# A change to a kernel

A Trainium2 kernel in Tile for eight cores. Each change is traced through the code before it is run; then its result is given, and at the end why.

## The inputs

From the reference program:

~~~python
D_MODEL = 1024
BATCH = 1
SEQ = 512
DEPTH = 2
GRID_W = 64
CTX_LEN = 256
N_MIXERS = 2
EPS = 1e-6
D_RNN = D_MODEL
RG_BLOCKS = 8
RG_BW = D_RNN // RG_BLOCKS
CONV_W = 4
LRU_C = 8.0
HEAD_DIM = 128
N_HEADS = D_MODEL // HEAD_DIM
N_KV = 2
GROUPS = N_HEADS // N_KV
Q_BLOCK = 128
ROPE_THETA = 10000.0
ROPE_AXIS_DIM = HEAD_DIM // 2
ROPE_NFREQ = ROPE_AXIS_DIM // 2
D_FF = 2816
N_EXPERTS = 8
TOP_K = 2
D_FF_EXPERT = 3584
MOE_BLOCK = 128
N_A = (DEPTH + 1) // 2
N_B = DEPTH // 2
N_DENSE = (DEPTH + 1) // 2
N_MOE = DEPTH // 2
kernel_name = "hybrid_rglru_gqa_moe_diffusion_block"
~~~

The reference program's inputs, by name, type and shape, before any split over the cores:

~~~text
x: bfloat16 [1, 512, 1024]
c: bfloat16 [1, 1024]
ctx: bfloat16 [1, 256, 1024]
c_ctx: bfloat16 [1024]
ada_w: bfloat16 [2, 1024, 6144]
ada_b: bfloat16 [2, 6144]
norm1_g: bfloat16 [2, 1024]
norm2_g: bfloat16 [2, 1024]
rg_w_in: bfloat16 [1, 1024, 2048]
rg_conv_w: bfloat16 [1, 4, 1024]
rg_conv_b: bfloat16 [1, 1024]
rg_w_a: bfloat16 [1, 2, 8, 128, 128]
rg_b_a: bfloat16 [1, 2, 1024]
rg_w_i: bfloat16 [1, 2, 8, 128, 128]
rg_b_i: bfloat16 [1, 2, 1024]
rg_lam: bfloat16 [1, 2, 1024]
rg_w_out: bfloat16 [1, 1024, 1024]
attn_w_qkv: bfloat16 [1, 1024, 1536]
attn_q_g: bfloat16 [1, 128]
attn_k_g: bfloat16 [1, 128]
attn_w_o: bfloat16 [1, 1024, 1024]
ffn_w1: bfloat16 [1, 1024, 2816]
ffn_w3: bfloat16 [1, 1024, 2816]
ffn_w2: bfloat16 [1, 2816, 1024]
moe_router: bfloat16 [1, 1024, 8]
moe_w1: bfloat16 [1, 8, 1024, 3584]
moe_w3: bfloat16 [1, 8, 1024, 3584]
moe_w2: bfloat16 [1, 8, 3584, 1024]
final_g: bfloat16 [1024]
~~~

## The kernel

This version passes the check below. Parts that the changes do not touch are left out, as marked.

~~~python
import ml_dtypes
import numpy as np
import concourse.bass as bass
import concourse.tile as tile
from concourse import mybir
BF = mybir.dt.bfloat16
F16 = mybir.dt.float16
F32 = mybir.dt.float32
I32 = mybir.dt.int32
AF = mybir.ActivationFunctionType
OP = mybir.AluOpType
AX = mybir.AxisListType
G8 = [list(range(8))]
EIGHT = ("core_a", "core_b", "hbm")
EPS = 1e-6
PREFETCH_DEPTH = 3
def input_shard_spec():
    return {
        "c": (None, EIGHT),
        "c_ctx": (EIGHT,),
        "ada_w": (None, EIGHT, None),
        "rg_conv_w": (None, None, EIGHT),
# ... lines 23 to 64 left out
_TAP = None
def kernel(tc, ins, outs):
    nc = tc.nc
    ins = {k: v[tuple(slice(None) for _ in v.shape)] for k, v in ins.items()}
    out = outs[0][:, :, :]
    V, S, T, P, Y = nc.vector, nc.scalar, nc.tensor, nc.gpsimd, nc.sync
# ... lines 71 to 75 left out
    def XS():
        st = ExitStack()
        stacks.append(st)
        return st
    es = ExitStack()
    def pool(name, bufs=1, stack=None, **kw):
        return (stack or es).enter_context(tc.tile_pool(name=name, bufs=bufs, reuse_waits="tile", **kw))
# ... lines 83 to 107 left out
    ET = mybir.EngineType
    NLE, GELU, SILU = "natural_log_exp_and_others", "gelu_apprx_tanh_and_others", "silu_and_others"
    S.preload_act_table_set(NLE)
    wq = []
    def wload(dst, src):
        i = Y.dma_start(out=dst, in_=src)
        ins_ = i.ins
        if len(wq) >= PREFETCH_DEPTH:
            tc.add_manual_dep(
                ins_, wq[-PREFETCH_DEPTH].name,
                mybir.DependencyInfo(mybir.DependencyClass.Sync, mybir.DependencyReason.DATA),
                reason="weight stream depth",
            )
        wq.append(ins_)
    try:
# ... lines 123 to 125 left out
        iof = res.tile([128, 1024], F16, name="iof")
        P.iota(iof[:], pattern=[[1, 1024]], base=0, channel_multiplier=0, allow_small_or_imprecise_dtypes=True)
        if _TAP:
            tapp = pool("tapp")
            tapb = tapp.tile([128, 768], F32, name="tapb")
            tapb2 = tapp.tile([128, 1536], BF, name="tapb2")
        w13p = pool("w13p")
# ... lines 133 to 138 left out
        cc = cst.tile([128, 2], BF, name="cc")
        Y.dma_start(out=cc[:, 0:1], in_=ins["c"].rearrange("o p -> p o"))
        S.dma_start(out=cc[:, 1:2], in_=ins["c_ctx"].rearrange("(p o) -> p o", o=1))
        adaV = rgp.tile([128, 8192], BF, name="adaV", tag="V")
        adaA, adaB = adaV[:, 0:2048], adaV[:, 2048:6144]
        Y.dma_start(out=adaA, in_=ins["ada_w"][0, :, 0:2048])
        sh = cst.tile([128, 3 * 128 + 24], BF, name="sh")
        Y.dma_start(out=sh[:], in_=t_shared[:, :])
        ident, rot, upper = sh[:, 0:128], sh[:, 128:256], sh[:, 256:384]
        tokc, ecol = sh[:, 384:392].rearrange("p (c q) -> p c q", c=4), sh[:, 392:408].rearrange("p (e c) -> p e c", e=4)
        prow = cst.tile([128, 2, 128], BF, name="prow")
        V.memset(prow[:], 0.0)
        xin = rgp.tile([128, 6, 1024], BF, name="xin", tag="X")
# ... lines 152 to 156 left out
        win = rgp.tile([128, 8, 2, 128], BF, name="win", tag="W")
        ones = cst.tile([128, 128], BF, name="ones")
        V.memset(ones[:], 1.0)
        epsc = cst.tile([128, 3], F32, name="epsc")
# ... lines 161 to 163 left out
        epsc = cst.tile([128, 3], F32, name="epsc")
# ... lines 165 to 171 left out
        th = cst.tile([128, 2], F32, name="th")
        sil = cst.tile([128, 4], F32, name="sil")
# ... lines 174 to 178 left out
        silb = cst.tile([128, 4], BF, name="silb")
# ... lines 180 to 182 left out
        def allgather(dst, src, pat):
            with tc.collective(replica_groups=G8, shared_outs=[dst], sems=1) as ccx:
                (recv,) = ccx.sems
                inc = ccx.remote_dma_broadcast_einops(dst, src, remote_sem=recv, repeat=pat)
                ccx.wait_inc(recv, inc, acquire=[dst])
        def alltoall(dst, src, pat):
            with tc.collective(replica_groups=G8, shared_outs=[dst], sems=1) as ccx:
                (recv,) = ccx.sems
                inc = ccx.remote_dma_broadcast_einops(dst, src, remote_sem=recv, rearrange=pat)
                ccx.wait_inc(recv, inc, acquire=[dst])
        def ada_cols(src, n, dst):
            pt = ps0.tile([128, 48, 4], F32, name="adaps", tag="adaps")
            for j in range(n):
                T.matmul(pt[:, j, :], lhsT=src[:, j * 128 : (j + 1) * 128], rhs=silb[:], start=True, stop=True)
            V.tensor_copy(dst, pt[:, 0:n, 0:2])
            return V.tensor_tensor(dst, in0=dst, in1=pt[:, 0:n, 2:4], op=OP.add)
        pa = act.tile([128, 16, 2], F32, name="pa")
        pa_done = ada_cols(adaA, 16, pa[:])
        modA = cst.tile([128, 16, 2], F32, name="modA")
        ga = act.tile([128, 8, 16, 2], F32, name="ga")
        allgather(ga[:], pa[:], "R p j c -> S p R j c")
        for h in range(2):
# ... lines 205 to 208 left out
            tc.add_manual_dep(wi.ins, pa_done.ins.name, mybir.DependencyInfo(mybir.DependencyClass.Sync, mybir.DependencyReason.DATA), reason="behind the first partial modulation")
# ... lines 210 to 218 left out
        wgate = rgp.tile([128, 4, 128], BF, name="wgate")
        Y.dma_start(out=wgate[:, 0:2, :], in_=ins["rg_w_a"][0].rearrange("d o c f -> c (d o) f"))
        Y.dma_start(out=wgate[:, 2:4, :], in_=ins["rg_w_i"][0].rearrange("d o c f -> c (d o) f"))
        xown = act.tile([96, 1024], BF, name="xown")
        Y.dma_start(out=xown[0:64, :], in_=ins["x"][0][bass.ds(pid * 64, 64), :])
        Y.dma_start(out=xown[64:96, :], in_=ins["ctx"][0][bass.ds(pid * 32, 32), :])
        core = cst.tile([128, 200], F32, name="core")
# ... lines 226 to 229 left out
        adaC = rgp.tile([128, 6144], BF, name="adaC", tag="Z")
        for q in range(6):
            wload(adaC[:, q * 1024 : (q + 1) * 1024], ins["ada_w"][1, :, q * 1024 : (q + 1) * 1024])
        pcol = cst.tile([128, 2, 128], F32, name="pcol")
        def param_cols(q):
            pt = ps0.tile([128, 128], BF, name="ptp", tag="adaps")
            T.transpose(pt[:], prow[:, q, :], ident)
            V.tensor_copy(pcol[:, q, :], pt[:])
# ... lines 238 to 244 left out
        ss = act.tile([128, 6], F32, name="ss")
        rstd = act.tile([128, 6], F32, name="rstd")
        hT = rgp.tile([128, 8, 768], BF, name="hT", tag="Y")
        junk = rgp.tile([128, 2, 1024], BF, name="junk", tag="junk")
        A1 = cst.tile([128, 8, 2], F32, name="A1")
        def x_stats(q):
            for t in (2 * q, 2 * q + 1):
                if t % 2 and q < 2:
                    V.scalar_tensor_tensor(junk[:, 1, :], in0=xin[:, t, :], scalar=1.0, in1=xin[:, t, :], op0=OP.mult, op1=OP.mult, accum_out=ss[:, t : t + 1])
                else:
                    S.activation(junk[:, 0, :], xin[:, t, :], AF.Square, accum_out=ss[:, t : t + 1])
            p2 = slice(2 * q, 2 * q + 2)
            S.activation(rstd[:, p2], ss[:, p2], AF.Ln, scale=1.0 / 1024, bias=epsc[:, 0:1])
            S.activation(rstd[:, p2], rstd[:, p2], AF.Exp, scale=-0.5)
        xtps = {}
        rsb = rgp.tile([128, 768], F32, name="rsb", tag="rsb")
        def x_transpose(q):
            pts = [psx.tile([128, 4, 256], BF, name=f"xtp{h}", tag=f"xtp{h}") for h in range(2)]
            for h in range(2):
                for t in (2 * q, 2 * q + 1):
                    for k in range(4 * h, 4 * h + 4):
                        T.transpose(pts[h][:, k % 4, (t % 2) * 128 : (t % 2) * 128 + 128], xin[:, t, k * 128 : (k + 1) * 128], ident)
            xtps[q] = pts
        def x_evict(q):
            V.tensor_copy(hT[:, 0:4, q * 256 : (q + 1) * 256], xtps[q][0][:])
            S.copy(hT[:, 4:8, q * 256 : (q + 1) * 256], xtps[q][1][:])
        def x_rstd(q):
            dg = rgp.tile([128, 2, 128], BF, name="dg", tag="dg", bufs=2)
            pt = ps0.tile([128, 256], F32, name="prs", tag="adaps")
            for i in range(2):
                V.tensor_scalar(dg[:, i, :], in0=ident, scalar1=rstd[:, 2 * q + i : 2 * q + i + 1], scalar2=None, op0=OP.mult)
            T.matmul(pt[:], lhsT=ones[:], rhs=dg[:].rearrange("p a b -> p (a b)"), start=True, stop=True)
            S.copy(rsb[:, q * 256 : (q + 1) * 256], pt[:])
        psB = XS()
        ps1 = pool("ps1", bufs=1, stack=psB, space=bass.MemoryType.PSUM)
        xbp = rgp.tile([128, 774], BF, name="xbp")
        P.memset(xbp[:], 0.0)
        gel = rgp.tile([128, 768], BF, name="gel")
        pgb = ps1.tile([128, 1024], F32, name="pgb")
        winm_ = attw.tile([128, 2, 8, 2, 128], BF, name="winm", tag="wqkv")
        winm = [winm_[:, c] for c in range(2)]
        bia = act.tile([128, 2, 2], F32, name="bia")
        def w_modulate(c):
            for k in range(8):
                if k % 2 and c == 0:
                    S.activation(winm[c][:, k], win[:, k], AF.Copy, scale=A1[:, k, c : c + 1])
                else:
                    V.tensor_scalar(winm[c][:, k], in0=win[:, k], scalar1=A1[:, k, c : c + 1], scalar2=None, op0=OP.mult)
        shb = act.tile([128, 8, 4], BF, name="shb")
        shl = act.tile([128, 8, 2], F32, name="shl")
        def shift_split():
            V.tensor_copy(shb[:, :, 0:2], modA[:, 0:8, :])
            V.tensor_tensor(shl[:], in0=modA[:, 0:8, :], in1=shb[:, :, 0:2], op=OP.subtract)
            V.tensor_copy(shb[:, :, 2:4], shl[:])
        def shift_bias():
            pt = ps0.tile([128, 2, 4], F32, name="pbi", tag="adaps")
            for h in range(2):
                for k in range(8):
                    T.matmul(pt[:, h, :], lhsT=win[:, k, h, :], rhs=shb[:, k, :], start=(k == 0), stop=(k == 7))
            V.tensor_copy(bia[:], pt[:, :, 0:2])
            V.tensor_tensor(bia[:], in0=bia[:], in1=pt[:, :, 2:4], op=OP.add)
        def w_in(q):
            w = winm[1 if q == 0 else 0]
            c = 1 if q == 0 else 0
            ts = slice(q * 256, (q + 1) * 256)
            px = ps1.tile([128, 512], F32, name="px", tag="px")
            for k in range(8):
                T.matmul(px[:, 0:256], lhsT=w[:, k, 0, :], rhs=hT[:, k, ts], start=(k == 0), stop=(k == 7))
            if q == 2:
                x_rstd(2)
            for k in range(8):
                T.matmul(pgb[:, 256 + q * 256 : 512 + q * 256], lhsT=w[:, k, 1, :], rhs=hT[:, k, ts], start=(k == 0), stop=(k == 7))
            return px
        def x_in(q, px):
            c = 1 if q == 0 else 0
            ts = slice(q * 256, (q + 1) * 256)
            o = (2, 261, 517)[q]
            V.tensor_tensor(xbp[:, o : o + 256], in0=px[:, 0:256], in1=rsb[:, ts], op=OP.mult)
            V.tensor_scalar(xbp[:, o : o + 256], in0=xbp[:, o : o + 256], scalar1=bia[:, 0, c : c + 1], scalar2=None, op0=OP.add)
        gins = []
        def gate_in(q):
            ts = slice(q * 256, (q + 1) * 256)
            c = 1 if q == 0 else 0
            if q == 0:
                gins.append(rgp.tile([128, 768], F32, name="gin", tag="junk"))
            gin = gins[0]
            V.tensor_tensor(gin[:, ts], in0=pgb[:, 256 + q * 256 : 512 + q * 256], in1=rsb[:, ts], op=OP.mult)
            S.activation(gel[:, ts], gin[:, ts], AF.Gelu_apprx_tanh, bias=bia[:, 1, c : c + 1])
        def warm(n, src, bank):
            for _ in range(n):
                T.matmul(bank, lhsT=ident, rhs=src, start=True, stop=True)
# ... lines 336 to 347 left out
        pd = ps1.tile([128, 512], F32, name="pd", tag="px")
        warm(4, xin[:, 1, 0:512], pd[:])
        shift_split()
        w_modulate(1)
# ... lines 352 to 361 left out
        dgw = rgp.tile([128, 4, 128], BF, name="dgw")
# ... lines 363 to 366 left out
        hb = cst.tile([128, 4], F32, name="hb")
        V.tensor_scalar(hb[:], in0=pcol[:, 1, 13:17], scalar1=0.5, scalar2=None, op0=OP.mult)
        nl = cst.tile([128, 2, 2], F32, name="nl")
# ... lines 370 to 375 left out
        xcb = rgp.tile([128, 768], BF, name="xcb")
        psW = XS()
        psw = pool("psw", bufs=2, stack=psW, side="right", space=bass.MemoryType.PSUM)
        for s0, n, o in ((0, 256, 0), (256, 512, 259)):
            pt = psw.tile([128, 1024], F32, name="pt", tag="pt")
# ... lines 381 to 390 left out
        spn = cst.tile([128, 2, 2], F32, name="spn")
# ... lines 392 to 396 left out
        pb = act.tile([128, 80, 2], F32, name="pb")
        for d in range(2):
            if d == 1:
                ada_cols(adaB, 32, pb[:, 0:32, :])
            gtl = rgp.tile([128, 4, 768], F32, name=f"gt{d}", tag="XY"[d])
            gts.append(gtl)
            for g in range(2):
                pt = psw.tile([128, 1024], F32, name="pt", tag="pt")
# ... lines 405 to 410 left out
        gb = rgp.tile([128, 8, 80, 2], F32, name="gb", tag="Z")
        allgather(gb[:], pb[:], "R p j c -> S p R j c")
        modB = cst.tile([128, 80, 2], F32, name="modB")
# ... lines 414 to 420 left out
        def cols3(name, src):
            t = cst.tile([128, 8, 3], F32, name=name)
            P.tensor_copy(t[:, :, 0:2], src[:, :, 0:1].to_broadcast([128, 8, 2]))
            P.tensor_copy(t[:, :, 2:3], src[:, :, 1:2])
            return t[:].rearrange("p k g -> p (k g)").unsqueeze(2).to_broadcast([128, 24, 32])
        def cols1(src):
            return src[:, :, 0:1].to_broadcast([128, 8, 64])
        def scaled(name, sc, g):
            t = cst.tile([128, 8, 2], F32, name=name)
            P.tensor_scalar(t[:], in0=sc, scalar1=1.0, scalar2=32.0, op0=OP.add, op1=OP.mult)
            P.tensor_tensor(t[:], in0=t[:], in1=g.unsqueeze(2).to_broadcast([128, 8, 2]), op=OP.mult)
            return t
# ... lines 433 to 442 left out
        fin2 = cst.tile([128, 8, 1], F32, name="fin2")
        P.tensor_scalar(fin2[:], in0=fing.unsqueeze(2), scalar1=32.0, scalar2=None, op0=OP.mult)
        F4 = cols1(fin2[:])
        wout = rgp.tile([128, 8, 1024], BF, name="wout", tag="V")
        for q in range(8):
            wload(wout[:, q, :], ins["rg_w_out"][0][q * 128 : (q + 1) * 128, :])
        fw1 = ffw.tile([128, 8, 352], BF, name="fw1")
        fw3 = ffw.tile([128, 8, 352], BF, name="fw3")
        fw2 = ffw.tile([128, 3, 1024], BF, name="fw2")
# ... lines 452 to 457 left out
        wqkv = attw.tile([128, 8, 1536], BF, name="wqkv", tag="wqkv")
        for q in range(8):
            wload(wqkv[:, q, :], ins["attn_w_qkv"][0][q * 128 : (q + 1) * 128, :])
        rt = cst.tile([128, 8, 8], BF, name="rt")
        wload(rt[:], ins["moe_router"][0].rearrange("(k p) e -> p k e", p=128))
        def wload13(pl, e, tag=None):
            t = pl.tile([128, 2, 8, 896], BF, name=f"w13_{e}", tag=tag or f"w13_{e}")
            for k in range(8):
                for q, nm in ((0, "moe_w1"), (1, "moe_w3")):
                    wload(t[:, q, k, :], ins[nm][0, e][k * 128 : (k + 1) * 128, :])
            return t
# ... lines 469 to 474 left out
        def decay(d):
            S.activation(aa[d], tr[d], AF.Exp, scale=spn[:, 0, d : d + 1], bias=spn[:, 0, d : d + 1])
        def decay2(d):
            S.activation(hh[d], tr[d], AF.Exp, scale=spn[:, 1, d : d + 1], bias=spn[:, 1, d : d + 1])
            S.activation(tr2[d], hh[d], AF.Ln, scale=-0.99999994, bias=1.0)
            S.activation(tr2[d], tr2[d], AF.Exp, scale=0.5)
# ... lines 481 to 493 left out
        ysd = rgp.tile([128, 8, 96], BF, name="ysd")
# ... lines 495 to 499 left out
        yr = rgp.tile([128, 8, 96], BF, name="yr")
        alltoall(yr[:], ysd[:], "R p S t -> S p R t")
        def grp(ap, n):
            return ap if n == 64 else ap.rearrange("p k (g t) -> p (k g) t", g=3)
        xT = res.tile([128, 8, 96], F32, name="xT")
        pt = psw.tile([128, 8, 96], BF, name="xto", tag="pt")
# ... lines 506 to 511 left out
        class Norm:
            def __init__(self, n, A, B, pp, wk, eng=P, tag="pss"):
                self.eng = eng
                self.n, self.A, self.B = n, A, B
                self.sq = wk.tile([128, 8, n], BF, name="sq", tag="sq")
                self.xa = wk.tile([128, 8, n], F32, name="xa", tag="xa")
                self.rs = wk.tile([128, n], F32, name="rs", tag="rs")
                self.pss = pp.tile([128, n], F32, name="pss", tag=tag)
            def cols(self, t, a, b):
                return t[:, a:b] if self.n == 64 else t[:, 3 * a : 3 * b]
            def part(self, a, b, xt):
                n = self.n
                S.activation(self.sq[:, a:b], xt, AF.Square)
                self.eng.tensor_tensor(grp(self.xa[:, a:b], n), in0=grp(xt, n), in1=self.cols(self.A, a, b), op=OP.mult)
            def sums(self, a, b):
                for k in range(a, b):
                    T.matmul(self.pss[:], lhsT=ones[:], rhs=self.sq[:, k, :], start=(k == 0), stop=(k == 7))
            def rstd(self):
                S.activation(self.rs[:], self.pss[:], AF.Ln, bias=epsc[:, 1:2])
                S.activation(self.rs[:], self.rs[:], AF.Exp, scale=-0.5)
            def out(self, a, b, dst):
                n = self.n
                rsb = self.rs[:].unsqueeze(1).to_broadcast([128, b - a, n])
                if self.B is None:
                    V.tensor_tensor(dst, in0=self.xa[:, a:b], in1=rsb, op=OP.mult)
                else:
                    V.tensor_tensor(self.xa[:, a:b], in0=self.xa[:, a:b], in1=rsb, op=OP.mult)
                    V.tensor_tensor(grp(dst, n), in0=grp(self.xa[:, a:b], n), in1=self.cols(self.B, a, b), op=OP.add)
# ... lines 540 to 542 left out
        wrm = ps2.tile([128, 512], F32, name="wrm")
        warm(16, ysd[:, :, 64:96], wrm[:, 0:256])
        for hb_ in range(2):
            pt = ps2.tile([128, 4, 96], F32, name=f"po{hb_}")
# ... lines 547 to 550 left out
            tm = act.tile([128, 4, 96], F32, name="tm", tag="tm", bufs=2)
# ... lines 552 to 560 left out
        h2s = [act.tile([128, 2, 96], BF, name=f"h2_{h}") for h in range(4)]
        hall_ = rgp.tile([128, 4, 8, 2, 96], BF, name="hall", tag="X")
# ... lines 563 to 572 left out
        hid = rgp.tile([128, 3, 768], BF, name="hid", tag="W")
        YP = ((0, 4), (4, 6), (6, 8))
        yfs = [rgp.tile([128, 8, b - a, 96], BF, name=f"yfs{a}", tag=t)[:] for (a, b), t in zip(YP, ("Y", "junk", "rsb"))]
        yfr_ = rgp.tile([128, 8 * 768], BF, name="yfr", tag="Z")
        yfr = [yfr_[:, a * 768 : b * 768].rearrange("p (r j t) -> p r j t", r=8, j=b - a) for a, b in YP]
        MS = ((0, 128), (128, 128), (256, 96))
        wrm = ps3.tile([128, 512], F32, name="py", tag="py0")
        warm(12, wout[:, 0, 0:512], wrm[:])
        for hf in range(2):
            pts = {}
            for kh in range(4):
                for mi, (m0, mn) in enumerate(MS):
                    for wi_, w in enumerate((fw1, fw3)):
                        if kh == 0:
                            pts[mi, wi_] = ps3.tile([128, 4, 96], F32, name=f"f{mi}{wi_}", tag=f"f{mi}{wi_}")
                        for k in range(2 * kh, 2 * kh + 2):
                            T.matmul(pts[mi, wi_][0:mn], lhsT=w[:, k, m0 : m0 + mn], rhs=hall[kh][:, hf * 4 : hf * 4 + 4, k - 2 * kh, :], start=(k == 0), stop=(k == 7))
                    if kh == 3:
                        sa = act.tile([128, 4, 96], F32, name="sa", tag="sa", bufs=2)
                        S.activation(sa[0:mn], pts[mi, 0][0:mn], AF.Silu)
                        V.tensor_tensor(hid[0:mn, mi, hf * 384 : (hf + 1) * 384].rearrange("p (s t) -> p s t", s=4), in0=sa[0:mn], in1=pts[mi, 1][0:mn], op=OP.mult)
        PT = ("py0", "py1", "f00", "f01", "f10", "f11", "f20", "f21")
        def ffn_out(pi):
            a, b = YP[pi]
            for j in range(a, b):
                for hf in range(2):
                    pt = ps3.tile([128, 4, 96], F32, name="py", tag=PT[(2 * j + hf) % 8])
                    for mi, (m0, mn) in enumerate(MS):
                        T.matmul(pt[:], lhsT=fw2[0:mn, mi, j * 128 : (j + 1) * 128], rhs=hid[0:mn, mi, hf * 384 : (hf + 1) * 384], start=(mi == 0), stop=(mi == 2))
                    if hf:
                        S.copy(yfs[pi][:, hf * 4 : hf * 4 + 4, j - a, :], pt[:])
                    else:
                        V.tensor_copy(yfs[pi][:, hf * 4 : hf * 4 + 4, j - a, :], pt[:])
# ... lines 606 to 617 left out
        wrm = ps4.tile([128, 512], F32, name="wrm")
        for pi, (a, b) in enumerate(YP):
            pt = ps4.tile([128, b - a, 96], F32, name=f"pf{pi}")
            for r in range(8):
                T.matmul(pt[:], lhsT=ident, rhs=yfr[pi][:, r], start=(r == 0), stop=(r == 7))
            tm = act.tile([128, 4, 96], F32, name="tm", tag="tm", bufs=2)
# ... lines 624 to 626 left out
            if pi:
                nrm.sums(*YP[pi - 1])
                warm(2, wqkv[:, 0, 0:512], wrm[:])
        nrm.sums(6, 8)
        warm(6, wqkv[:, 0, 0:512], wrm[:])
        nrm.rstd()
        tap("x2T", xT[:])
        h3 = act.tile([128, 8, 96], BF, name="h3")
# ... lines 635 to 642 left out
        wo = act.tile([128, 8, 1024], BF, name="wo")
# ... lines 644 to 648 left out
        pqs = [ps6.tile([128, 4, 64], F32, name=f"pq{h}", tag=f"b{h}") for h in range(2)]
        pkv = ps6.tile([128, 2, 512], F32, name="pkv", tag="pS", bufs=2)
        pk = pkv[:, 0, 0:192].rearrange("p (g t) -> p g t", g=2)
        pv = ps6.tile([96, 256], F32, name="pv", tag="b2")[:]
        pkr = ps6.tile([128, 2, 512], F32, name="pkr", tag="pS", bufs=2)
        kkp = [pkr[:, 0, 192 * i : 192 * i + 192].rearrange("p (g t) -> p g t", g=2) for i in range(2)]
        zer = act.tile([128, 512], BF, name="zer")
        V.memset(zer[:], 0.0)
        gq = cst.tile([128, 2], F32, name="gq")
        V.tensor_copy(gq[:, 0:1], pcol[:, 1, 19:20])
        V.tensor_scalar(gq[:, 1:2], in0=pcol[:, 1, 20:21], scalar1=float(128 ** 0.5), scalar2=None, op0=OP.mult)
        class QK:
            def __init__(self, pt, nh, n, gcol, dst, nm):
                self.pt, self.nh, self.n, self.gcol, self.dst, self.nm = pt, nh, n, gcol, dst, nm
                mk = lambda nme, dt: act.tile([128, nh, n], dt, name=nme + nm)
                self.sq, self.rs, self.qn, self.qnb = mk("sq", BF), mk("rs", F32), mk("qn", F32), mk("qnb", BF)
                if nm == "k":
                    self.pss, self.pr = kkp
                else:
                    pss = ps6.tile([128, nh, n], F32, name="pss" + nm, tag="b2")
                    pr = ps6.tile([128, nh, n], F32, name="pr" + nm, tag="b3")
                    self.pss, self.pr = pss[:], pr[:]
            def square(self):
                S.activation(self.sq[:], self.pt, AF.Square)
                T.matmul(self.pss, lhsT=ones[:], rhs=self.sq[:], start=True, stop=True)
            def normed(self):
                S.activation(self.rs[:], self.pss[:], AF.Ln, bias=epsc[:, 2:3])
                S.activation(self.rs[:], self.rs[:], AF.Exp, scale=-0.5)
                V.scalar_tensor_tensor(self.qn[:], in0=self.pt, scalar=self.gcol, in1=self.rs[:], op0=OP.mult, op1=OP.mult)
                V.tensor_copy(self.qnb[:], self.qn[:])
                T.matmul(self.pr, lhsT=rot, rhs=self.qnb[:], start=True, stop=True)
            def cosine(self):
                nh, n = self.nh, self.n
                V.tensor_tensor(self.qn[:], in0=self.qn[:], in1=cosT[:, 0:n].unsqueeze(1).to_broadcast([128, nh, n]), op=OP.mult)
            def rope(self):
                nh, n = self.nh, self.n
                V.tensor_tensor(self.rs[:], in0=self.pr, in1=sinT[:, 0:n].unsqueeze(1).to_broadcast([128, nh, n]), op=OP.mult)
                V.tensor_tensor(self.dst, in0=self.qn[:], in1=self.rs[:], op=OP.add)
        ksb = act.tile([128, 2, 96], BF, name="ksb")
        qsb = act.tile([128, 8, 64], BF, name="qsb")
        vsb = act.tile([96, 256], BF, name="vsb")
        kall = act.tile([128, 8, 2, 96], BF, name="kall")
        vall = act.tile([96, 8, 256], BF, name="vall")
        kk = QK(pk, 2, 96, gq[:, 1:2], ksb[:], "k")
        qq = [QK(pqs[h][:], 4, 64, gq[:, 0:1], qsb[:, 4 * h : 4 * h + 4, :], f"q{h}") for h in range(2)]
        def proj_q(h):
            for k in range(8):
                T.matmul(pqs[h // 4][:, h % 4, :], lhsT=wqkv[:, k, h * 128 : (h + 1) * 128], rhs=h3[:, k, 0:64], start=(k == 0), stop=(k == 7))
# ... lines 697 to 717 left out
        oT = act.tile([128, 8, 64], BF, name="oT")
        pSs, pps = {}, {}
        qq[0].normed()
        qq[1].square()
        warm(4, wqkv[:, 0, 0:512], pkr[:, 1, :])
        qq[0].cosine()
        qq[0].rope()
        def scores(gi):
            pS = ps6.tile([128, 2, 512], F32, name="pS", tag="pS", bufs=2)
            for hf in range(2):
                T.matmul(pS[:, hf, 0:384], lhsT=qsb[:, 2 * gi : 2 * gi + 2, :], rhs=kall[:, hf * 4 : hf * 4 + 4, gi // 2, :], start=True, stop=True)
            pSs[gi] = pS
        def softmax(gi):
            pS = pSs[gi]
            mx = act.tile([128, 1], F32, name="mx", tag="mx", bufs=2)
            V.tensor_reduce(mx[:], in_=pS[:, :, 0:384], axis=AX.XY, op=OP.max, negate=True)
            pp_ = act.tile([128, 2, 384], BF, name="pp_", tag="pp_", bufs=2)
            sm = act.tile([128, 1], F32, name="sm", tag="sm", bufs=2)
            S.activation(pp_[:], pS[:, :, 0:384], AF.Exp, bias=mx[:], accum_out=sm[:])
            pps[gi] = (pp_, sm)
        def normalize(gi):
            pp_, sm = pps[gi]
            V.reciprocal(sm[:], sm[:])
            V.tensor_scalar(pp_[:], in0=pp_[:], scalar1=sm[:], scalar2=None, op0=OP.mult)
        pTs = {}
        def transp(gi):
            ppf = pps[gi][0][:].rearrange("p a b -> p (a b)")
            pT = ps6.tile([96, 8, 128], BF, name="pT", tag="b2" if gi < 2 else "pS", bufs=1 if gi < 2 else 2)
            for r in range(8):
                T.transpose(pT[:, r, :], ppf[:, r * 96 : (r + 1) * 96], ident)
            ptT = act.tile([96, 8, 128], BF, name="ptT", tag="ptT", bufs=2)
            (S.copy if gi == 2 else V.tensor_copy)(ptT[:], pT[:])
            pTs[gi] = ptT
        def pv_(gi):
            g = gi // 2
            for r in range(8):
                T.matmul(po[:, gi, :], lhsT=vall[:, r, g * 128 : (g + 1) * 128], rhs=pTs[gi][:, r, :], start=(r == 0), stop=(r == 7))
            V.tensor_copy(oT[:, 2 * gi : 2 * gi + 2, :].rearrange("p h t -> p (h t)"), po[:, gi, :])
        def w_o(gi):
            for j in range(8):
                for h in (2 * gi, 2 * gi + 1):
                    T.matmul(pw[:, j, :], lhsT=wo[:, h, j * 128 : (j + 1) * 128], rhs=oT[:, h, :], start=False, stop=(h == 7 and j == 7))
# ... lines 760 to 766 left out
        po = ps6.tile([128, 4, 128], F32, name="po", tag="b3")
        pw = ps6.tile([128, 8, 64], F32, name="pw", tag="b0")
        T.matmul(pw[:].rearrange("p a b -> p (a b)"), lhsT=ident, rhs=zer[:], start=True, stop=False)
        fil = ps6.tile([128, 512], F32, name="fil", tag="b1")
        warm(6, wqkv[:, 0, 0:512], fil[:])
        normalize(0)
        scores(2)
        softmax(2)
        warm(2, wqkv[:, 0, 0:512], fil[:])
        transp(0)
        normalize(1)
        scores(3)
        softmax(3)
        warm(3, wqkv[:, 0, 0:512], fil[:])
        transp(1)
        pv_(0)
        normalize(2)
        warm(3, wqkv[:, 0, 0:512], fil[:])
        transp(2)
        pv_(1)
# ... lines 787 to 795 left out
        x3 = res.tile([128, 8, 64], F32, name="x3")
        tm3 = act.tile([128, 8, 64], F32, name="tm3")
# ... lines 798 to 803 left out
        wrm = ps6.tile([128, 2, 512], F32, name="wrm", tag="pS", bufs=2)
        wsrc = w13[0][:, 0, 0, 0:512]
        warm(3, wsrc, wrm[:, 0])
        nrm.sums(0, 4)
        warm(1, wsrc, wrm[:, 0])
        nrm.sums(4, 8)
        warm(6, wsrc, wrm[:, 0])
        nrm.rstd()
        tap("x3", x3[:])
        h4 = act.tile([128, 8, 64], F32, name="h4")
        h4b = act.tile([128, 8, 64], BF, name="h4b")
        h4t = [act.tile([64, 512], BF, name=f"h4t{h}") for h in range(2)]
        rtf = cst.tile([128, 8, 8], F32, name="rtf")
        V.tensor_copy(rtf[:], rt[:])
        pl = ps6.tile([64, 8], F32, name="pl", tag="b3")
# ... lines 819 to 826 left out
        for h in range(2):
            pt = ps6.tile([64, 4, 128], BF, name=f"ph4_{h}", tag="pS", bufs=2)
# ... lines 829 to 831 left out
        lg = res.tile([64, 8], F32, name="lg")
        V.tensor_copy(lg[:], pl[:])
        m8 = res.tile([64, 8], F32, name="m8")
        V.max(m8[:], lg[:])
        i8 = res.tile([64, 8], mybir.dt.uint32, name="i8")
        V.max_index(i8[:], m8[:], lg[:])
        gt = res.tile([64, 1], F32, name="gt")
# ... lines 839 to 843 left out
        tk = res.tile([64, 4], F32, name="tk")
# ... lines 845 to 850 left out
        h4a = [moep.tile([128, 4, 512], BF, name=f"h4a{h}") for h in range(2)]
        wrm = ps6.tile([128, 2, 512], F32, name="wrm", tag="pS", bufs=2)
        warm(7, wsrc, wrm[:, 0])
        tka = res.tile([128, 4, 4], F32, name="tka")
        with tc.collective(replica_groups=G8, shared_outs=[tka[:], h4a[0][:], h4a[1][:]], sems=3) as ccx:
# ... lines 856 to 863 left out
        def wload2(q, t):
            w2[q] = t
            for e in range(4):
                wload(t[:, e * 7 : e * 7 + 7, :], ins["moe_w2"][0, e].rearrange("(m p) d -> p m d", p=128)[:, :, q * 256 : (q + 1) * 256])
        w2a = mwk.tile([128, 28, 256], BF, name="w2a")
        wload2(0, w2a[:])
        sab = []
        for q in range(2):
            t = mwk.tile([128, 2, 512], BF, name=f"sab{q}", tag=f"sab{q}")
            P.memset(t[:], 0.0)
            sab.append(t)
        sidx = res.tile([128, 8], F32, name="sidx")
        P.iota(sidx[:], pattern=[[128, 8]], base=0, channel_multiplier=1, allow_small_or_imprecise_dtypes=True)
        yjs = []
        for q in range(2):
            yjs.append([])
            for h in range(2):
                t = mwk.tile([128, 768], BF, name=f"yj{q}{h}", tag=f"yj{q}{h}")
# ... lines 882 to 885 left out
        ps10 = pool("ps10", bufs=1, stack=psK, space=bass.MemoryType.PSUM)
        acc = []
        for q in range(4):
            t = psacc.tile([128, 512], F32, name=f"acc{q}")
            S.activation(t[:].rearrange("p (a b) -> p a b", a=4), ones[:].unsqueeze(1).to_broadcast([128, 4, 128]), AF.Copy, scale=0.0)
            acc.append(t)
        loc = res.tile([128, 4, 2], F32, name="loc")
        V.tensor_scalar(loc[:], in0=tka[:, :, 0:2], scalar1=ebase, scalar2=None, op0=OP.subtract)
        M12 = res.tile([128, 2, 4, 4], BF, name="M12")
        for q in range(2):
            V.tensor_tensor(M12[:, q], in0=ecol, in1=loc[:, :, q].unsqueeze(1).to_broadcast([128, 4, 4]), op=OP.is_equal)
        M = res.tile([128, 16], BF, name="M")
        V.tensor_tensor(M[:], in0=M12[:, 0].rearrange("p e c -> p (e c)"), in1=M12[:, 1].rearrange("p e c -> p (e c)"), op=OP.add)
        pgs = [ps10.tile([128, 512], F32, name=f"pg{q}") for q in range(2)]
        pc = ps10.tile([128, 2, 16], F32, name="pc")
        ptib = ps10.tile([128, 512], F32, name="ptib")
        pti = ptib[:, 0:160].rearrange("p (c q f) -> p c q f", c=4, q=8)
        for i, w_ in ((1, ones[:]), (0, upper)):
            for q in range(2):
                T.matmul(pc[:, i, :], lhsT=w_, rhs=M12[:, q].rearrange("p e c -> p (e c)"), start=(q == 0), stop=(q == 1))
        for q in range(4):
            warm(1, w13[0][:, 0, 0, 0:512], pgs[q % 2][:])
        pcs = res.tile([128, 2, 16], F32, name="pcs")
        V.tensor_copy(pcs[:], pc[:])
        blk = pcs[:].rearrange("p q (b c) -> p q b c", c=2)
        rf = res.tile([128, 12], F32, name="rf")
        ri = res.tile([1, 16], I32, name="ri")
# ... lines 913 to 916 left out
        prel = res.tile([128, 16], F32, name="prel")
# ... lines 918 to 921 left out
        def more_counts():
            V.tensor_scalar(ri[:, 12:16], in0=rfh[0:1, :, 0], scalar1=0.0, scalar2=256.0, op0=OP.max, op1=OP.min)
# ... lines 924 to 926 left out
        ri2 = res.tile([1, 22], I32, name="ri2")
        len2 = res.tile([128, 2, 8], F32, name="len2")
        pfx = [res.tile([128, 2, 8], F32, name=f"pfx{i}") for i in range(3)]
        exc2 = res.tile([128, 2, 8], F32, name="exc2")
        rg2 = res.tile([128, 16], F32, name="rg2")
        pos2 = res.tile([128, 16], F32, name="pos2")
        def scatter_order():
            def by_half(ap):
                return ap.rearrange("p (e h c) -> p e h c", e=4, h=2)
            def from_half(t):
                return t[:].rearrange("p h (e c) -> p e h c", e=4)
# ... lines 938 to 960 left out
        def registers(en, src, lo, hi, vmin, vmax):
            _, vals = nc.values_load_multi_w_load_instructions(src[0:1, lo:hi], engines=[ets[en]], min_val=vmin, max_val=vmax, skip_runtime_bounds_check_because="clamped to these bounds when the table is written")
            return list(vals)
        def set_shapes(en, ids, vals):
            for col, nreg in zip(ids, vals):
                sr = engs[en].shape_register(col)
                engs[en].move_shape([sr], [[(1, nreg)]])
                regs[en, col] = sr
        def load_counts(en, lo=0, hi=4):
            set_shapes(en, range(lo, hi), registers(en, ri, 8 + lo, 8 + hi, 1, 512))
        def load_parts(lo, hi):
            set_shapes("T", range(16 + lo, 16 + hi), registers("T", ri, lo, hi, 1, 256))
        def load_cuts(en, lo, hi):
            for e in range(lo, hi):
                set_shapes(en, (16 + e,), registers(en, ri, 2 * e, 2 * e + 1, 1, 256))
            for e, v in enumerate(registers(en, ri, 12 + lo, 12 + hi, 0, 256)):
                regs[en, lo + e, "h"] = v
        def load_chunk(i):
            lo = i if i < 6 else i + 10
            set_shapes("T", range(4 + i, 6 + i), registers("T", ri2, lo, lo + 2, 1, 256 if i < 6 else 128))
        def load_starts(en, h):
            for e, v in enumerate(registers(en, ri2, 6 + 3 * h, 9 + 3 * h, 0, 512)):
                regs[en, e + 1, "o"] = v
        def shaped(en, ap, col):
            return ap.shape_from_register(regs[en, col])
        def dyn(en, ap, e):
            return shaped(en, ap, e)
        def at(en, e):
            return bass.ds(regs[en, e, "o"], 256) if e else slice(0, 256)
        def sel_rows(e, eng, sel=None, cs=range(4)):
            if sel is None:
                sel = mwk.tile([128, 4, 256], BF, name="sel", tag="sel", bufs=2)
            for c in cs:
                eng.tensor_scalar(sel[:, c, :], in0=iof[:, 1:257], scalar1=prel[:, 4 * e + c : 4 * e + c + 1], scalar2=None, op0=OP.is_equal)
            return sel
# ... lines 996 to 1004 left out
        pz = res.tile([128, 2, 4], F32, name="pz")
        pt4 = res.tile([128, 2, 4, 4], F32, name="pt4")
        tv = res.tile([128, 4, 5], BF, name="tv")
        es_ = res.tile([128, 8], F32, name="es_")
        est = res.tile([128, 8], F32, name="est")
        pt2h = res.tile([128, 2, 2, 4], F32, name="pt2h")
        def slot_tables():
            for q in range(2):
                P.tensor_tensor(pt4[:, q], in0=M12[:, q], in1=pos2[:].rearrange("p (e c) -> p e c", e=4), op=OP.mult)
            P.tensor_tensor(pt2h[:], in0=pt4[:, :, 0:2], in1=pt4[:, :, 2:4], op=OP.add)
            P.tensor_tensor(pz[:], in0=pt2h[:, :, 0], in1=pt2h[:, :, 1], op=OP.add)
            P.tensor_scalar(pz[:], in0=pz[:], scalar1=-1.0, scalar2=None, op0=OP.add)
        def slot_experts():
            for h in range(2):
                sl = slice(4 * h, 4 * h + 4)
                P.tensor_scalar(es_[:, sl], in0=sidx[:, sl], scalar1=exc2[:, h, 2:3], scalar2=None, op0=OP.is_ge)
                for e in (2, 3):
                    P.tensor_scalar(est[:, sl], in0=sidx[:, sl], scalar1=exc2[:, h, 2 * e : 2 * e + 1], scalar2=None, op0=OP.is_ge)
                    P.tensor_tensor(es_[:, sl], in0=es_[:, sl], in1=est[:, sl], op=OP.add)
            P.tensor_copy(tv[:, :, 0:2], tokc)
            P.tensor_copy(tv[:, :, 2:3], loc[:, :, 0:1])
            P.tensor_copy(tv[:, :, 3:5], tka[:, :, 2:4])
        hidm = mwk.tile([128, 28, 512], BF, name="hidm", tag="hidm")
        selg = mwk.tile([128, 8, 256], BF, name="selg")
        def scatter_ids(c):
            sb = mwk.tile([128, 1024], BF, name="selab", tag="selab", bufs=4)
            s2 = mwk.tile([128, 1024], BF, name="selb", tag="selb")
            P.tensor_scalar(sb[:], in0=iof[:], scalar1=pz[:, 0, c : c + 1], scalar2=None, op0=OP.is_equal)
            P.tensor_scalar(s2[:], in0=iof[:], scalar1=pz[:, 1, c : c + 1], scalar2=None, op0=OP.is_equal)
            P.tensor_tensor(sb[:], in0=sb[:], in1=s2[:], op=OP.add)
            return sb
        def scatter_ids_v(c, step, sb):
            if step == 0:
                sb = mwk.tile([128, 1024], BF, name="selab", tag="selab", bufs=4)
                V.tensor_scalar(sb[:], in0=iof[:], scalar1=pz[:, 0, c : c + 1], scalar2=None, op0=OP.is_equal)
            else:
                sl = slice(512 * step - 512, 512 * step)
                V.scalar_tensor_tensor(sb[:, sl], in0=iof[:, sl], scalar=pz[:, 1, c : c + 1], in1=sb[:, sl], op0=OP.is_equal, op1=OP.add)
            return sb
        def scatter_sums(c, sb):
            for q in range(8):
                T.matmul(pti[:, c, q, :], lhsT=sb[:, q * 128 : (q + 1) * 128], rhs=tv[:, c, :], start=True, stop=True)
        def scatter_rows():
            tis = res.tile([128, 8, 5], F32, name="tis")
            V.tensor_reduce(tis[:], in_=pti.rearrange("p c q f -> p q f c"), axis=AX.X, op=OP.add)
            V.tensor_tensor(tis[:, :, 0:1], in0=tis[:, :, 0:1], in1=tis[:, :, 1:2], op=OP.add)
            V.tensor_tensor(es_[:], in0=es_[:], in1=tis[:, :, 2], op=OP.is_equal)
            gsl = res.tile([128, 8], F32, name="gsl")
            V.tensor_tensor(gsl[:], in0=tis[:, :, 3], in1=tis[:, :, 4], op=OP.subtract)
            V.tensor_tensor(gsl[:], in0=gsl[:], in1=es_[:], op=OP.mult)
            V.tensor_tensor(gsl[:], in0=gsl[:], in1=tis[:, :, 4], op=OP.add)
            return tis, gsl
        def scatter_row(q):
            V.tensor_scalar(selg[:, q, :], in0=iof[:, 256 * (q // 4) : 256 * (q // 4) + 256], scalar1=tis[:, q, 0:1], scalar2=gsl[:, q : q + 1], op0=OP.is_equal, op1=OP.mult)
        xgs = []
        def gather(e, ks, banks):
            if len(xgs) == e:
                xgs.append([mwk.tile([128, 4, 512], BF, name=f"xg{i}", tag=f"xg{i}", bufs=2) for i in range(2)])
            for k in ks:
                pt = banks[k % len(banks)]
                for h in range(2):
                    sh_ = 16 + 2 * e + h
                    for c in (2 * h, 2 * h + 1):
                        T.matmul(shaped("T", pt[:, 256 * h : 256 * h + 256], sh_), lhsT=h4a[k // 4][:, c, (k % 4) * 128 : (k % 4) * 128 + 128], rhs=shaped("T", sels[e][:, c, :], sh_), start=(c % 2 == 0), stop=(c % 2 == 1))
                xg = xgs[e][k % 2][:, k // 2]
                en, cp = ("V", V.tensor_copy) if k % 2 and not e else ("S", lambda o, i: S.activation(o, i, AF.Copy))
                cp(shaped(en, xg[:, 0:256], 16 + e), shaped(en, pt[:, 0:256], 16 + e))
                cp(xg[:, bass.ds(regs[en, e, "h"], 256)], pt[:, 256:512])
        warm(2, wsrc, ptib[:])
        gather(0, range(6), pgs + acc)
        load_counts("T", 0, 1)
        gather(0, (6,), pgs)
        load_parts(2, 4)
        gather(0, (7,), pgs)
        load_cuts("S", 1, 4)
        load_counts("S", 1, 4)
        load_counts("V", 0, 4)
        warm(4, wsrc, ptib[:])
        sels.append(sel_rows(1, V))
        slot_tables()
        sbs = [scatter_ids(0), scatter_ids(1)]
        slot_experts()
        sbv = {}
        for e in range(4):
            for m in range(7):
                ma, mb = acc[2 * (m % 2)], acc[2 * (m % 2) + 1]
                for pt, q in ((ma, 0), (mb, 1)):
                    for k in range(8):
                        T.matmul(dyn("T", pt[:], e), lhsT=w13[e][:, q, k, m * 128 : (m + 1) * 128], rhs=dyn("T", xgs[e][k % 2][:, k // 2], e), start=(k == 0), stop=(k == 7))
                sa, sb = sab[m % 2][:, 0, :], sab[m % 2][:, 1, :]
                S.activation(dyn("S", sa, e), dyn("S", ma[:], e), AF.Silu)
                V.tensor_copy(dyn("V", sb, e), dyn("V", mb[:], e))
                V.tensor_tensor(hidm[:, e * 7 + m, :], in0=sa, in1=sb, op=OP.mult)
                if e < 3 and m == 2:
                    load_counts("T", e + 1, e + 2)
                if e < 2 and m == 5:
                    load_parts(2 * e + 4, 2 * e + 6)
                if e == 2 and m > 3:
                    load_chunk(2 * (m - 4))
                if e == 3 and m < 3:
                    load_chunk(6 + 2 * m)
                if e == 3 and m == 3:
                    load_starts("S", 1)
                    load_starts("V", 0)
                if e < 3:
                    gather(e + 1, ((0, 1), (2, 3), (4,), (5,), (6,), (7,), ())[m], pgs)
                if e < 2 and m in (4, 5):
                    if m == 4:
                        sels.append(sel_rows(e + 2, V, cs=(0, 1)))
                    else:
                        sel_rows(e + 2, V, sels[-1], cs=(2, 3))
                if e == 2 and m < 6:
                    sbv[2 + m // 3] = scatter_ids_v(2 + m // 3, m % 3, sbv.get(2 + m // 3))
                if e == 3 and m == 1:
                    for c, sb_ in enumerate(sbs + [sbv[2], sbv[3]]):
                        scatter_sums(c, sb_)
                    tis, gsl = scatter_rows()
                if e == 3 and m > 1:
                    scatter_row(m - 2)
            if e == 0:
                w13.append(wload13(w13p, 3, "w13_0"))
            if e == 1:
                w2b = w13p.tile([128, 2, 28, 256], BF, name="w2b", tag="w13_1")
                wload2(1, w2b[:, 0])
                wload2(2, w2b[:, 1])
            if e == 2:
                w2c = w2p.tile([128, 2, 28, 256], BF, name="w2c", tag="w13_2")
                wload2(3, w2c[:, 0])
        for q in range(5, 8):
            scatter_row(q)
        S.preload_act_table_set(NLE)
        psK.close()
        psK = XS()
        ps10 = pool("ps12", bufs=1, stack=psK, space=bass.MemoryType.PSUM)
        pys = acc
        ge_t = mwk.tile([128, 8, 64], F32, name="ge_t", tag="selb")
        sqf = mwk.tile([128, 8, 64], BF, name="sqf")
        xaf = mwk.tile([128, 8, 64], BF, name="xaf")
        pssf = ps10.tile([64, 1], F32, name="pssf")
        oall = mwk.tile([128, 4, 4, 256], BF, name="oall", tag="w2a")
        rall = mwk.tile([128, 4, 4], F32, name="rall")
        orow = [mwk.tile([64, 256], BF, name=f"orow{q}", tag=t, bufs=b) for q, (t, b) in enumerate((("sab0", 1), ("sab1", 1), ("sel", 2), ("xg1", 2)))]
        ysls, ymss, ymrs = {}, {}, {}
        def stage2(j):
            q, jj = j // 2, j % 2
            for e in range(4):
                for m in range(7):
                    T.matmul(dyn("T", pys[e][:], e), lhsT=w2[q][:, e * 7 + m, jj * 128 : (jj + 1) * 128], rhs=dyn("T", hidm[:, e * 7 + m, :], e), start=(m == 0), stop=(m == 6))
                V.tensor_copy(yjs[jj][0][:, at("V", e)], pys[e][:, 0:256])
                S.copy(yjs[jj][1][:, at("S", e)], pys[e][:, bass.ds(regs["S", e, "h"], 256)])
        pt2 = ps10.tile([128, 8, 128], BF, name="mt")
        def turn(j):
            for c in range(8):
                o, i_ = pt2[:, c, :], ident
                if j and c % 4:
                    o, i_ = shaped("T", o, 9 + 3 * (c // 4) + c % 4), shaped("T", i_, 9 + 3 * (c // 4) + c % 4)
                T.matmul(o, lhsT=yjs[j % 2][c // 4][:, (c % 4) * 128 : (c % 4) * 128 + 128], rhs=i_, start=True, stop=True, is_transpose=True)
            ysl = mwk.tile([128, 8, 128], BF, name="ysl", tag="selab", bufs=4)
            if j == 7:
                V.tensor_copy(ysl[:, 0:4], pt2[:, 0:4])
                S.copy(ysl[:, 4:8], pt2[:, 4:8])
            else:
                V.tensor_copy(ysl[:], pt2[:])
            ysls[j] = ysl
        def scatter(j):
            q, jj = j // 2, j % 2
            if jj == 0:
                ymss[q] = mwk.tile([128, 8, 2, 64], BF, name="yms", tag="yms", bufs=2)
            pt = acc[0] if j == 7 else ps10.tile([128, 512], F32, name="sc", tag="sc")
            for h in range(2):
                dst = pt[:, 256 * h : 256 * h + 256]
                for c in range(4):
                    if c:
                        T.matmul(shaped("T", dst, 3 + 3 * h + c), lhsT=ysls[j][:, 4 * h + c, :], rhs=shaped("T", selg[:, 4 * h + c, :], 3 + 3 * h + c), start=False, stop=(c == 3))
                    else:
                        T.matmul(dst, lhsT=ysls[j][:, 4 * h, :], rhs=selg[:, 4 * h, :], start=True, stop=False)
            src = pt[:].rearrange("p (c s t) -> p s c t", c=4, s=8)
            dst = ymss[q][:, :, jj, :].rearrange("p s (c t) -> p s c t", c=4)
            if not jj:
                S.copy(dst, src)
                return
            if j == 7:
                V.tensor_copy(dst[:, 0:4], src[:, 0:4])
                S.copy(dst[:, 4:8], src[:, 4:8])
            else:
                V.tensor_copy(dst, src)
            ymrs[q] = mwk.tile([128, 8, 2, 64], BF, name="ymr", tag="ymr", bufs=2)
            outs_ = [ymrs[q][:]] + ([oall[:, q - 2]] if q >= 2 else [])
            with tc.collective(replica_groups=G8, shared_outs=outs_, sems=len(outs_)) as ccx:
                incs = [ccx.remote_dma_broadcast_einops(ymrs[q][:], ymss[q][:], remote_sem=ccx.sems[0], rearrange="R p S j t -> S p R j t")]
                if q >= 2:
                    incs.append(bcast_rows(ccx, ccx.sems[1], q - 2))
                for sem, n_, o in zip(ccx.sems, incs, outs_):
                    ccx.wait_inc(sem, n_, acquire=[o])
        def bcast_rows(ccx, sem, q):
            return ccx.remote_dma_broadcast_einops(oall[:, q], orow[q][:], remote_sem=sem, repeat="R (p c) f -> S (R p) c f", sizes={"c": 4})
        def finish(q):
            pt = ps10.tile([128, 2, 64], F32, name="pfin", tag="pfin")
            for r in range(8):
                T.matmul(pt[:], lhsT=ident, rhs=ymrs[q][:, r, :, :], start=(r == 0), stop=(r == 7))
            sl = slice(2 * q, 2 * q + 2)
            V.tensor_tensor(ge_t[:, sl, :], in0=pt[:], in1=G4[:, sl, :], op=OP.mult)
            V.tensor_tensor(x3[:, sl, :], in0=x3[:, sl, :], in1=ge_t[:, sl, :], op=OP.add)
            S.activation(sqf[:, sl], x3[:, sl], AF.Square)
            V.tensor_tensor(xaf[:, sl], in0=x3[:, sl], in1=F4[:, sl], op=OP.mult)
            pend.append(q)
        pend = []
        rst = mwk.tile([64, 4], F32, name="rst")
        V.memset(rst[:], 0.0)
        def sums():
            while pend:
                q = pend.pop(0)
                for k in (2 * q, 2 * q + 1):
                    T.matmul(pssf[:], lhsT=sqf[:, k, :], rhs=ones[:, 0:1], start=(k == 0), stop=(k == 7))
                pot = ps10.tile([64, 2, 128], BF, name="pot", tag="pfin")
                for k in range(2):
                    T.transpose(pot[:, k, :], xaf[:, 2 * q + k, :], ident)
                pot = pot[:].rearrange("p a b -> p (a b)")
                if q == 3:
                    S.activation(rst[:, 0:1], pssf[:], AF.Ln, bias=epsc[0:64, 1:2])
                    S.activation(rst[:, 0:1], rst[:, 0:1], AF.Exp, scale=-0.5)
                    V.tensor_scalar(orow[q][:], in0=pot, scalar1=rst[:, 0:1], scalar2=None, op0=OP.mult)
                else:
                    S.copy(orow[q][:], pot)
        stage2(0)
        stage2(1)
        turn(0)
        for j in range(8):
            if j < 6:
                stage2(j + 2)
            if j < 7:
                turn(j + 1)
            sums()
            scatter(j)
            if j >= 3 and j % 2:
                finish(j // 2 - 1)
        sums()
        finish(3)
        sums()
        ofin = [mwk.tile([128, 768], BF, name=f"ofin{c}", tag=t, bufs=b) for c, (t, b) in enumerate((("hidm", 1), ("xg0", 2), ("selab", 4), ("selab", 4)))]
        rows = out[0].rearrange("(p c) d -> p c d", c=4)
        with tc.collective(replica_groups=G8, shared_outs=[oall[:, 2], rall[:], oall[:, 3]], sems=3) as ccx:
            s0, s1, s2 = ccx.sems
            i0 = bcast_rows(ccx, s0, 2)
            i1 = ccx.remote_dma_broadcast_einops(rall[:], rst[:], remote_sem=s1, repeat="R (p c) e -> S (R p) c e", sizes={"c": 4})
            i2 = bcast_rows(ccx, s2, 3)
            ccx.wait_inc(s0, i0, acquire=[oall[:, 2]])
            ccx.wait_inc(s1, i1, acquire=[rall[:]])
            ccx.wait_inc(s2, i2, acquire=[oall[:, 3]])
        psK.close()
        for c in range(4):
            src, dst = oall[:, 0:3, c, :], ofin[c][:].rearrange("p (q f) -> p q f", q=3)
            if c == 3:
                S.activation(dst, src, AF.Copy, scale=rall[:, c, 0:1])
            else:
                V.tensor_scalar(dst, in0=src, scalar1=rall[:, c, 0:1], scalar2=None, op0=OP.mult)
        for c in (0, 3, None, 1, 2):
            if c is None:
                Y.dma_start(out=rows[:, :, 768:1024], in_=oall[:, 3])
            else:
                Y.dma_start(out=rows[:, c, 0:768], in_=ofin[c][:])
    except Tapped:
        for st in reversed(stacks):
            st.close()
    es.close()
~~~

## The check

Each version is built for the chip and then run in the instruction-level simulator with its race detector on. The run must end, and the outputs must be finite and agree with the reference within bounds. A version can fail by a data race, a semaphore race, a deadlock, NaN or inf, wrong values, a read of memory that it has not written, or a refusal by the build. The simulator fills memory that was never written with NaN and refuses most reads of bytes that still belong to an earlier tile. Tile gives a tile its slot at its first write; tiles of one tag take their slots in the order in which the code first writes them, while other ready work may be reordered; a deadlock over slots is found when the kernel is built.

## Change 1, to the kernel above

~~~diff
--- before.py
+++ after.py
@@ -1072,14 +1072,16 @@
                 cp(xg[:, bass.ds(regs[en, e, "h"], 256)], pt[:, 256:512])
         warm(2, wsrc, ptib[:])
         gather(0, range(6), pgs + acc)
+        warm(3, wsrc, ptib[:])
         load_counts("T", 0, 1)
         gather(0, (6,), pgs)
+        warm(2, wsrc, ptib[:])
         load_parts(2, 4)
         gather(0, (7,), pgs)
         load_cuts("S", 1, 4)
         load_counts("S", 1, 4)
         load_counts("V", 0, 4)
-        warm(4, wsrc, ptib[:])
+        warm(2, wsrc, ptib[:])
         sels.append(sel_rows(1, V))
         slot_tables()
         sbs = [scatter_ids(0), scatter_ids(1)]
@@ -1130,8 +1132,6 @@
             if e == 2:
                 w2c = w2p.tile([128, 2, 28, 256], BF, name="w2c", tag="w13_2")
                 wload2(3, w2c[:, 0])
-        for q in range(5, 8):
-            scatter_row(q)
         S.preload_act_table_set(NLE)
         psK.close()
         psK = XS()
@@ -1228,6 +1228,8 @@
                     S.copy(orow[q][:], pot)
         stage2(0)
         stage2(1)
+        for q in range(5, 8):
+            scatter_row(q)
         turn(0)
         for j in range(8):
             if j < 6:
@@ -1235,6 +1237,8 @@
             if j < 7:
                 turn(j + 1)
             sums()
+            if j == 7:
+                warm(2, wsrc, acc[3][:])
             scatter(j)
             if j >= 3 and j % 2:
                 finish(j // 2 - 1)
~~~

### Trace

1. The diff, hunk by hunk.
 - Hunk 1 adds `warm(3, wsrc, ptib[:])` and `warm(2, wsrc, ptib[:])` inside expert 0's gather, and cuts a later warm from 4 to 2. It touches PSUM tile `ptib` and the source `w13[0][:, 0, 0, 0:512]`.
 - Hunk 2 removes `scatter_row(5..7)` before `psK.close()`.
 - Hunk 3 puts the same three calls after `stage2(1)`. They touch `selg`, `iof`, `tis` and `gsl`.
 - Hunk 4 adds `warm(2, wsrc, acc[3][:])` before `scatter(7)`. It touches bank `acc[3]` and, through `wsrc`, the tile `w13[0]`.

2. Hunk 1, bank and shape. `ptib` is [128, 512] F32, 2048 bytes, one bank. Each `warm` matmul has `lhsT=ident` [128,128] BF and a [128,512] BF source, with `start=True, stop=True`. Could a warm wipe `pti`? `pti` is `ptib[:, 0:160]`, first written by `scatter_sums` at e == 3, m == 1, with `start=True` for each (c, q). All the warms precede that in TensorE order, and the Trainium skill's tensor engine page says matmuls start and complete in program order. No `pti` value exists yet when they run.

3. Hunk 1, source. At this point `w13[0]` is live: expert 3's load is traced only at the end of e == 0. The neighbours `gather(0, (6,), pgs)` and `load_parts(2, 4)` use other banks and registers. `warm` takes no shape register, so the loads around it do not alter it.

4. Hunks 2 and 3, producer before consumer. Rows of `selg` by time: inside e == 3, m = 2..6 write rows 0..4. Rows 5, 6 and 7 now come after `stage2(1)`. First readers: `scatter(0)` reads `selg[:, 4 * h + c, :]` for 4h + c = 0..7, and it is traced after `turn(0)`, `stage2(2)` and `turn(1)`. Every row is therefore written first, under the same name.

5. Do the moved calls still find their inputs? `tis` and `gsl` are `res` tiles returned by `scatter_rows()`, and neither lives in PSUM. `psK.close()` ends the stack that holds `pti`, but `scatter_row` does not read it. `iof` is in `res`. For q = 7 the slice is `iof[:, 256:512]`, inside 1024. `selg` has its own default tag, so `ge_t` taking `selb` and `ysl` taking `selab` do not displace it.

6. Hunk 4, bank. On the pass j = 5 `stage2(7)` is the last to fill `pys[3]`, which is `acc[3]`, and its evictions read it through V and S. At j = 7, `scatter(7)` takes `acc[0]`, not `acc[3]`. The warm is a WAR against those evictions, which Tile orders. The bank itself is free of trouble.

7. Hunk 4, source. Which bytes is `wsrc` at j = 7? It was bound once: `wsrc = w13[0][:, 0, 0, 0:512]`. `wload13` gives a tile `tag or f"w13_{e}"`, so expert 0 has tag `w13_0`; at the end of e == 0, `w13.append(wload13(w13p, 3, "w13_0"))` makes another tile of that tag. `w13p = pool("w13p")` has bufs=1, so there is one slot. The call that made `w13[0]` is in a left-out part, but reusing `"w13_0"` for expert 3 shows the intended sharing with expert 0.

8. Following the slot. `w13[3]` gets it at its first `wload` write, after the release of `w13[0]`. A release depends on all accessors of the tile. Before the change the last accessors were the e == 0 matmuls at m = 6. Now they include the two warms before `scatter(7)`.

9. Can those warms run before expert 3's load? Their destination is `acc[3]`. For e == 3 and odd m, `mb = acc[2 * (m % 2) + 1]` is `acc[3]`, written by matmuls whose `lhsT` is `w13[3][:, 1, k, ...]`. `stage2(0..7)` then writes `acc[3]` again from `hidm` rows 21..27, which also derive from `w13[3]`. The warms must follow all of these by WAW and WAR on the same tile, so reordering cannot hoist them.

10. The ring: the load of `w13[3]` waits for release of `w13[0]`; the release waits for the j == 7 warms; the warms wait for earlier writes and reads of `acc[3]`; those wait for the load of `w13[3]`. Nothing breaks it, since there is no second buffer in `w13p`.

11. Does stale reading come first instead? That would need the slot to be handed over while `w13[0]` still had a pending reader, which the release rule forbids. The cycle is met while slots are assigned.

12. Weighing. Hunks 1 to 3 hold up: sources live, rows written before `scatter(0)`. The fault in hunk 4 is certain on every schedule, and precedes any run: a slot deadlock over tag `w13_0` is forecast, found at build.

Verdict before the run: it deadlocks (chance of passing: 3 in 100).

### Result

The version deadlocked.

~~~text
concourse.bass_interp.DeadlockException: Deadlock detected!
Tile w13_3_2209 (needed by I-2210, InstDMACopy from kernel.py::113) is waiting for a slot of tag 'w13_0' of pool 'w13p' (bufs=1); all of that tag's slots are held by w13_0_656.
If the tiles on a line above must be live at the same time, raise bufs= for their tag or give some of them another tag.
Core 0, ins I-2211, InstDMACopy from kernel.py::113 deadlocked waiting for instruction I-2210, InstDMACopy from kernel.py::113 to start in instruction I-2211
Core 0, ins I-2212, InstDMACopy from kernel.py::113 deadlocked waiting for instruction I-2211, InstDMACopy from kernel.py::113 to start in instruction I-2212
Core 0, ins I-2216, InstDMACopy from kernel.py::113 deadlocked waiting for instruction I-2215, InstDMACopy from /opt
~~~

## Trying a fix

Steps 7 to 10 found it: I-2210, a `wload` write, needs w13_3_2209, while w13_0_656 holds the only slot of `w13_0` (bufs=1) for hunk 4's `wsrc`. The cut message adds queue followers. The repair needs a source alive at j == 7: `hidm`, as in `stage2(7)`.

~~~diff
--- before.py
+++ after.py
@@ -1239,5 +1239,5 @@
             sums()
             if j == 7:
-                warm(2, wsrc, acc[3][:])
+                warm(2, hidm[:, 27, :], acc[3][:])
             scatter(j)
             if j >= 3 and j % 2:
~~~

The last reads of `w13[0]` are again expert 0's matmuls, so expert 3's load gets its slot. `hidm[:, 27, :]` is [128, 512] BF, wholly written at e == 3, m == 6; `ofin[0]` takes tag `hidm` only after the loop, so its release closes no ring. `acc[3]` has no reader after `stage2(7)`. The remaining risk is a fault that the build stop hid, perhaps in the moved `scatter_row` calls, whose inputs look sound. Chance of passing: 92 in 100.

The patched version passed the check.

The run confirms that the late read of `w13[0]` was the whole obstacle: the build and the simulated run now pass, though the patched version was not run on a chip. The patch cures the fault. It keeps both late warms at full width and gives up nothing of the change, and `hidm`'s release merely gains two more readers. The moved `scatter_row` calls and the `ptib` warms passed with it, though no run tested them alone.

## Why change 1 failed

The deciding rule is Tile's release rule, which the trace states and the message does not spell out: a tile gives up its slot only after its last accessor, however late that accessor is traced. Before the change, the printed `wsrc` warms were safe because they stood ahead of expert 0's loop, so none of them waited for anything that expert 3's load feeds.

On a chip. The build stops while the instructions are being ordered, so no program exists and nothing reaches a chip.

The trace in hindsight. The forecast was right. Steps 7 to 10 decided it, and they hold. Step 7 inferred expert 0's tag because its call is left out; the message's list of slot holders confirms it. The patched version keeps the moved `scatter_row` calls and the `ptib` warms, so its pass supports steps 2 to 5. It also supports step 6: the late warms still write `acc[3]`, and only their source has changed.

To carry over. When an instruction is added late in a kernel, check whether a later tile of the same tag needs the slot of a tile that it uses. If the tag has no other slot, the build deadlocks when that instruction must wait, through any of its operands, for work that depends on the later tile.
